# Transformer layer with causal differential attention and a routed mixture of experts

A Trainium2 kernel in Tile, and a series of changes to it. Each change is traced through the code, then its result is given.

The kernel normalizes 1024 tokens, projects them head by head, and runs causal differential attention over 128-token tiles. It then applies the output projection, routes each token, and runs 16 experts in rounds of 140 rows each. Precision is kept by splitting operands into a high part, written by ScalarE, and a low part, written by VectorE or GpSimd, and summing the products in PSUM, with a last `tensor_reduce` on VectorE for the experts. Weights stream in through `raw` tiles, become `mH` and `mL` tiles, and are consumed by `products`; rows are gathered from `xn_dram` and added into `out` by indirect DMA. The code enters `tc.manual_schedule()`, and the traces take the work of each engine in its written order; the slots of the tile pools hold a writer back until the earlier tile's readers have finished.

## The inputs

The reference program's inputs, by name, type and shape:

~~~text
x: float32 [1, 1024, 1024]
norm_mix: float32 [1, 1024]
norm_ffn: float32 [1, 1024]
da_w_in: float32 [1, 1024, 3072]
da_q_norm: float32 [1, 64]
da_k_norm: float32 [1, 64]
da_lambda_q1: float32 [1, 64]
da_lambda_k1: float32 [1, 64]
da_lambda_q2: float32 [1, 64]
da_lambda_k2: float32 [1, 64]
da_subln: float32 [1, 128]
da_w_out: float32 [1, 1024, 1024]
nsa_w_in: float32 [0, 1024, 1840]
nsa_q_norm: float32 [0, 64]
nsa_k_norm: float32 [0, 3, 64]
nsa_cmp_pos: float32 [0, 2, 32, 64]
nsa_cmp_w1: float32 [0, 2, 2048, 256]
nsa_cmp_w2: float32 [0, 2, 256, 64]
nsa_w_out: float32 [0, 1024, 1024]
gdn_w_in: float32 [0, 1024, 4112]
gdn_conv_w: float32 [0, 4, 3072]
gdn_a_log: float32 [0, 8]
gdn_dt_bias: float32 [0, 8]
gdn_out_norm: float32 [0, 128]
gdn_w_out: float32 [0, 1024, 1024]
lru_w_in: float32 [0, 1024, 2048]
lru_conv_w: float32 [0, 4, 1024]
lru_conv_b: float32 [0, 1024]
lru_w_a: float32 [0, 4, 256, 256]
lru_b_a: float32 [0, 1024]
lru_w_x: float32 [0, 4, 256, 256]
lru_b_x: float32 [0, 1024]
lru_lambda: float32 [0, 1024]
lru_w_out: float32 [0, 1024, 1024]
moe_w_group: float32 [1, 1024, 4]
moe_b_group: float32 [1, 4]
moe_w_router: float32 [1, 1024, 16]
moe_b_router: float32 [1, 16]
moe_w_gate: float32 [1, 16, 1024, 512]
moe_w_up: float32 [1, 16, 1024, 512]
moe_w_down: float32 [1, 16, 512, 1024]
~~~

## The kernel

This version passes the check below. Parts that the changes do not touch are left out, as marked.

~~~python
from contextlib import ExitStack
import concourse.bass as bass
import concourse.tile as tile
from concourse import mybir
from concourse._compat import with_exitstack
F32 = mybir.dt.float32
F32R = mybir.dt.float32r
BF = mybir.dt.bfloat16
I32 = mybir.dt.int32
AF = mybir.ActivationFunctionType
OP = mybir.AluOpType
AX = mybir.AxisListType
PSUM = bass.MemoryType.PSUM
DRAM = bass.MemoryType.DRAM
T = 1024
D = 1024
H = 8
NT = T // 128
NK = D // 128
LAMBDA_INIT = 0.2
EPS = 1e-6
NE = 16
FE = 512
CAP = 140
REM = CAP - 128
XW = D + NE
RSQRT_MAGIC = 0x5F3759DF
@with_exitstack
def trunk_layer_kernel(ctx, tc, a, out, dbg=None):
    nc = tc.nc
    vec, act, pool, pe, sp = nc.vector, nc.scalar, nc.gpsimd, nc.tensor, nc.sync
    ctx.enter_context(tc.manual_schedule())
    cst = ctx.enter_context(tc.tile_pool(name="cst", bufs=1))
    dram = ctx.enter_context(tc.tile_pool(name="dram", bufs=1, space=DRAM))
    def f(ap):
        return ap.bitcast(F32)
    uid = [0]
    def rsqrt(src, n, pl, tag, eng=None, bufs=2):
        eng = eng or pool
        t = pl.tile([128, 2, n], F32, name="rs_" + tag, bufs=bufs)
        y, u = t[:, 0], t[:, 1]
        eng.tensor_scalar(y.bitcast(I32), src.bitcast(I32), -0.5, float(RSQRT_MAGIC), op0=OP.mult, op1=OP.add)
        for _ in range(3):
            eng.tensor_mul(u, y, y)
            if eng is pool:
                eng.tensor_mul(u, u, src)
                eng.tensor_scalar(u, u, -0.5, 1.5, op0=OP.mult, op1=OP.add)
                eng.tensor_mul(y, y, u)
            else:
                eng.scalar_tensor_tensor(u, u, -0.5, src, op0=OP.mult, op1=OP.mult)
                eng.scalar_tensor_tensor(y, u, 1.5, y, op0=OP.add, op1=OP.mult)
        return y
    ident = cst.tile([128, 128], F32, name="ident")
    pool.memset(ident, 0.0)
    pool.affine_select(ident, ident, pattern=[[1, 128]], compare_op=OP.not_equal, fill=1.0,
                       base=0, channel_multiplier=-1)
    o_dram = dram.tile([H - 2, 128, T], F32, name="o_dram")
    xn_dram = dram.tile([T, XW], F32, name="xn_dram")
    xin = a["x"].rearrange("b (t p) d -> (b t) p d", p=128)
    w_in = a["da_w_in"].rearrange("o (c p) (s h e) -> p (o c) s h e", p=128, s=3, h=H)
    big = ctx.enter_context(tc.tile_pool(name="big", bufs=8))
    wp = ctx.enter_context(tc.tile_pool(name="wp", bufs=11))
    def big_tile(shape, dt, name):
        return big.tile(shape, dt, name=name, tag="b8")
    def w_tile(shape, dt, name):
        return wp.tile(shape, dt, name=name, tag="w")
    rt = ctx.enter_context(tc.tile_pool(name="rt", bufs=1))
    wr = rt.tile([128, NK, 20], F32, name="wr")
    b20 = rt.tile([128, 20], F32, name="b20")
    gcol = rt.tile([128, NK], F32, name="gcol")
    ramp = rt.tile([128, 4], F32, name="ramp")
    before = rt.tile([128, 128], BF, name="before")
    ones = rt.tile([128, 128], BF, name="ones")
    slot1 = rt.tile([128, CAP], BF, name="slot1")
    tokp = rt.tile([128, NT, 4], BF, name="tokp")
    dump = rt.tile([128, 2], F32, name="dump")
    rmask = rt.tile([128, 4], F32, name="rmask")
    thr = rt.tile([128, 8], F32, name="thr")
    rank1 = rt.tile([128, NT, NE], F32, name="rank1")
    cnt1 = rt.tile([128, NE], F32, name="cnt1")
    ia = rt.tile([128, NE, 4], F32, name="ia")
    ir = rt.tile([128, 4, 4], F32, name="ir")
    gidx = rt.tile([128, NE + 4], I32, name="gidx")
    sidx = rt.tile([128, NE + 4], I32, name="sidx")
    nround = rt.tile([128, 1], I32, name="nround")
    def routing_constants():
# ... lines 87 to 103 left out
        pool.memset(rmask, 1.0)
        pool.affine_select(rmask, rmask, pattern=[[-REM, 4]], compare_op=OP.is_ge, fill=0.0,
                           base=0, channel_multiplier=1)
        pool.affine_select(rmask, rmask, pattern=[[REM, 4]], compare_op=OP.is_ge, fill=0.0,
                           base=REM - 1, channel_multiplier=-1)
        pool.iota(tokp[:, :, 0], pattern=[[1, NT]], base=0, channel_multiplier=0, **imp)
        pool.iota(tokp[:, :, 1], pattern=[[0, NT]], base=0, channel_multiplier=1, **imp)
# ... lines 111 to 113 left out
    def index_masks(t):
        pm = w_tile([128, NE * CAP], BF, "pm")
        def main(e):
            vec.tensor_scalar(pm[:, e * 128:e * 128 + 128], slot1[:, :128], rank1[:, t, e:e + 1], None,
                              op0=OP.is_equal)
        def rem():
            vec.tensor_tensor(pm[:, NE * 128:].rearrange("p (b j s) -> p b j s", b=4, j=4),
                              slot1[:, None, None, 128:].to_broadcast([128, 4, 4, REM]),
                              rank1[:, t].rearrange("p (j b) -> p b j", b=4)[:, :, :, None].to_broadcast([128, 4, 4, REM]),
                              op=OP.is_equal)
        return pm, [lambda: main(order[0]), rem] + [lambda e=e: main(e) for e in order[1:]]
    def index_add(t, pm, ps_pool, tag, first, part=None):
        ps = ps_pool.tile([128, NE + 4, 4], F32, name="ix", tag=tag, bufs=1)
        lo, hi = {None: (0, NE), 0: (0, 1), 1: (1, NE)}[part]
        for e in range(lo, hi):
            pe.matmul(ps[:, e], lhsT=pm[:, e * 128:e * 128 + 128], rhs=tokp[:, t], start=True, stop=True)
        if part != 1:
            for b in range(4):
                m = NE * 128 + b * 4 * REM
                pe.matmul(ps[:4 * REM, NE + b], lhsT=pm[:, m:m + 4 * REM], rhs=tokp[:, t], start=True, stop=True)
        if first:
            vec.tensor_copy(ia, ps[:, :NE])
            vec.tensor_copy(ir[:4 * REM], ps[:4 * REM, NE:])
        else:
            vec.tensor_add(ia[:, lo:hi], ps[:, lo:hi], ia[:, lo:hi])
            if part != 1:
                vec.tensor_add(ir[:4 * REM], ps[:4 * REM, NE:], ir[:4 * REM])
    def gather_index(lo, hi):
        src, p = (ia[:, lo:hi], 128) if hi <= NE else (ir, 4 * REM)
        u = rt.tile([128, NE], F32, name="ixu", bufs=2)[:p, :hi - lo]
        vec.scalar_tensor_tensor(u, src[:p, :, 0], 128.0, src[:p, :, 1], op0=OP.mult, op1=OP.add)
        vec.tensor_copy(gidx[:p, lo:hi], u)
    def scatter_index():
        for p, lo, n, src in ((128, 0, NE, ia), (4 * REM, NE, 4, ir)):
            u = rt.tile([128, 2, NE], F32, name="ixs", bufs=2)
            tok, d = u[:p, 0, :n], u[:p, 1, :n]
            vec.scalar_tensor_tensor(tok, src[:p, :, 0], 128.0, src[:p, :, 1], op0=OP.mult, op1=OP.add)
            vec.tensor_scalar(d, src[:p, :, 2], dump[:p, 1:2], dump[:p, 0:1], op0=OP.mult, op1=OP.add)
            vec.tensor_add(sidx[:p, lo:lo + n], tok, d)
    hT = {}
    es_ps, es_att = ExitStack(), ExitStack()
    if True:
        psS = es_ps.enter_context(tc.tile_pool(name="psS", bufs=2, space=PSUM))
        psQ = es_ps.enter_context(tc.tile_pool(name="psQ", bufs=1, space=PSUM))
        att = es_att.enter_context(tc.tile_pool(name="att", bufs=1))
        bias = att.tile([128, T], F32, name="bias")
# ... lines 160 to 163 left out
        W = {}
        WC = ((0, 3), (3, 6), (6, 8))
        def load_w(h):
            for j, (c0, c1) in enumerate(WC):
                if j < 2:
                    r = w_tile([128, 3, 384], F32, "wraw")
                else:
                    r = att.tile([128, 2, 384], F32, name="wraw2")
                for c in range(c0, c1):
                    sp.dma_start(r[:, c - c0].rearrange("p (s e) -> p s e", s=3), w_in[:, c, :, h, :])
                W["r", h, j] = r
        def split_w(h, c):
            j = c // 3
            if c % 3 == 0:
                W["H", h, j] = w_tile([128, 3, 384], F32R, "wH")
                W["L", h, j] = w_tile([128, 3, 384], F32R, "wL")
            wh, wl, r = W["H", h, j][:, c % 3], W["L", h, j][:, c % 3], W["r", h, j][:, c % 3]
            g = gm[:, c:c + 1]
            act.activation(wh, r, AF.Copy, scale=g)
            vec.scalar_tensor_tensor(wl, r, g, f(wh), op0=OP.mult, op1=OP.subtract)
        xt, RX = {}, {}
        def load_x(t):
            xt[t] = w_tile([128, D], F32, "xraw")
            sp.dma_start(xt[t], xin[t])
        def norm_x(tiles, eng):
            n = len(tiles)
            ss = att.tile([128, 2], F32, name="ssx", bufs=2)[:, :n]
            for i, t in enumerate(tiles):
                sq = att.tile([128, D], F32, name="sqx", tag="pdT", bufs=2)
                act.activation(sq, xt[t], AF.Square, accum_out=ss[:, i:i + 1])
            eng.tensor_scalar(ss, ss, 1.0 / D, EPS, op0=OP.mult, op1=OP.add)
            r = rsqrt(ss, n, att, f"x{n}", eng, 8)
            for i, t in enumerate(tiles):
                RX[t] = r[:, i:i + 1]
        def transpose_x(t):
# ... lines 199 to 201 left out
            if t % 2 and t < 4:
                p8 = psS.tile([128, NK, 128], F32, name="tp8", tag="sc")
            for g in range(2):
                ps = p8[:, 4 * g:4 * g + 4] if t % 2 and t < 4 else psQ.tile([128, 4, 128], F32, name="tp", bufs=2)
# ... lines 206 to 213 left out
        gm8 = att.tile([NK, 128], F32, name="gm8")
        sp.dma_start(gm8, a["norm_mix"].rearrange("o (c p) -> (o c) p", p=128))
        gm = att.tile([128, NK], F32, name="gm")
        gq = att.tile([128, 2], F32, name="gq")
        sub08 = cst.tile([128, 1], F32, name="sub08")
        nlam = cst.tile([128, 1], F32, name="nlam")
        AH, AL, KM, VV = {}, {}, {}, {}
        QK, SS = {}, {}
        LEAD = 4
        def qkv(h, t, part):
            if part == 0:
                if h == 0 and t < LEAD and t % 2:
                    qkv.ps = psQ.tile([128, 384], F32, name="qkv", tag="po", bufs=1)
                elif (8 * h + t >= LEAD and (t - LEAD) % NT in (0, 2)):
                    qkv.ps = psS.tile([128, 384], F32, name="qkv", tag="sc")
                else:
                    qkv.ps = psQ.tile([128, 384], F32, name="qkv", tag="qkv", bufs=1)
            ps = qkv.ps
            for c in range(4 * part, 4 * part + 4):
                for x, w in ((0, "H"), (0, "L"), (1, "H")):
                    pe.matmul(ps, lhsT=hT[t][:, x, c], rhs=W[w, h, c // 3][:, c % 3],
                              start=(c == 0 and x == 0 and w == "H"), stop=(c == 7 and x == 1))
            if part == 1:
                rs = RX[t]
                if t % 2 == 0:
                    QK[h, t // 2] = att.tile([128, 2, 4, 64], F32, name="qk", bufs=2)
                    SS[h, t // 2] = att.tile([128, 2, 4], F32, name="ssq", bufs=2)
                qk = QK[h, t // 2][:, t % 2]
                act.activation(qk.rearrange("p a b -> p (a b)"), ps[:, :256], AF.Copy, scale=rs)
                v = att.tile([128, 2, 128], F32R, name="vHL", bufs=13)
                vb = att.tile([128, 128], BF, name="vb", bufs=13)
# ... lines 245 to 247 left out
                sq = att.tile([128, 4, 64], F32, name="sqk")
# ... lines 249 to 251 left out
        QN = {}
        def qk_norm(h, p):
# ... lines 254 to 257 left out
            qn = att.tile([128, 2, 4, 2, 64], F32, name="qn")
# ... lines 259 to 262 left out
        def qk_transpose(h, p):
            qn = QN.pop((h, p))
            if p == 0:
                KM[h] = att.tile([128, 2, T], F32R, name="KM")
            ahp = att.tile([128, 2, 2, 128], F32R, name="AH", bufs=2)
            alp = att.tile([128, 2, 2, 128], F32R, name="AL", bufs=2)
            both = []
            for j in range(2):
                ps = psQ.tile([128, 4, 128], F32, name="tp", bufs=2)
# ... lines 272 to 283 left out
        S, SC, PDT, OU, SM = {}, {}, {}, {}, {}
        def scores(h, t):
            w = 128 * (t + 1)
            n = 1 if w <= 512 else 2
            wc = w // n
            st = [att.tile([128, T], F32, name=f"st{c}", bufs=2 - c) for c in range(2)]
            S[h, t] = st[0]
            if h not in SM:
                SM[h] = att.tile([128, NT, 4], F32, name="sm", bufs=2)
            sm = SM[h][:, t]
            nm = att.tile([128, 2], F32, name="nm", bufs=2)
            tiles = []
            for c in range(2):
                if n == 2 or c == 0:
                    p2 = psS.tile([128, 2, 512], F32, name="sc")
                ps = p2 if n == 2 else p2[:, c:c + 1]
                tiles.append(ps)
                for k in range(n):
# ... lines 302 to 305 left out
        def biased(h, t, c):
            st, sm, nm, tiles, n, wc, w = SC[h, t]
            sv = st[c][:, :w].rearrange("p (n w) -> p n w", n=n)
            bv = bias[:, T - w:].rearrange("p (n w) -> p n w", n=n)
            vec.tensor_tensor_reduce(sv, tiles[c][:, :n, :wc], bv, -1.0, 3e38, OP.add, OP.min, nm[:, c:c + 1])
        def expo(h, t, c):
            st, sm, nm, tiles, n, wc, w = SC[h, t]
            act.activation(st[c][:, :w], st[c][:, :w], AF.Exp, scale=-1.0, bias=nm[:, c:c + 1],
                           accum_out=sm[:, c:c + 1])
        def combine(h, t):
            st, sm, nm, tiles, n, wc, w = SC.pop((h, t))
            vec.reciprocal(sm[:, 2:3], sm[:, 1:2])
            vec.scalar_tensor_tensor(sm[:, 3:4], sm[:, 0:1], nlam, sm[:, 2:3], op0=OP.mult, op1=OP.mult)
            vec.scalar_tensor_tensor(st[0][:, :w], st[1][:, :w], sm[:, 3:4], st[0][:, :w],
                                     op0=OP.mult, op1=OP.add)
        def pd_transpose(h, t):
            st = S.pop((h, t))
            ph = att.tile([128, NT, 128], F32R, name="pdH", tag="pdT", bufs=2)
            pl = att.tile([128, NT, 128], BF, name="pdL", bufs=2)
            PDT[h, t] = ph, pl
            for g in range(0, t + 1, 4):
                n = min(4, t + 1 - g)
                ps = psQ.tile([128, 4, 128], F32, name="tp", tag="po" if t < 4 else "tp", bufs=1 if t < 4 else 2)
# ... lines 329 to 332 left out
        def pv(h, t):
            if h not in OU:
                OU[h] = {}, att.tile([128, NT], F32, name="sso", bufs=2)
            ou, sso = OU[h]
            if t % 4 == 0:
                ou[t // 4] = att.tile([128, 4, 128], F32, name="ou", bufs=3)
            ph, pl = PDT.pop((h, t))
            ps = psQ.tile([128, 2, 128], F32, name="po", bufs=1)
# ... lines 341 to 353 left out
            sq = att.tile([128, 128], F32, name="sqo")
            act.activation(sq, o, AF.Square, accum_out=sso[:, t:t + 1])
        ON = {}
        def o_norm(h):
            ou, sso = OU[h]
            sm = SM.pop(h)
            e = att.tile([128, 2, NT], F32, name="epso")
# ... lines 361 to 367 left out
        def o_transpose(h):
            ou, sso = OU.pop(h)
            oT = att.tile([128, T], F32, name="oT")
            for g in range(2):
                ps = psQ.tile([128, 4, 128], F32, name="tp", bufs=2)
# ... lines 373 to 382 left out
        def load_gain():
            R["gain"] = w_tile([128, D], F32, "gffn")
            g = a["norm_ffn"]
            sp.dma_start(R["gain"], bass.AP(tensor=g.tensor, offset=g.offset, ap=[[0, 128], [1, D]]))
        def load_wout(k):
            wo["r", k] = w_tile([128, 2, 512], F32, "woraw")
            c, d = 2 * (k % 4), 512 * (k // 4)
            sp.dma_start(wo["r", k], w_out[:, c:c + 2, d:d + 512])
        def split_wout(k):
            wo[k] = big_tile([128, 2, 2, 512], F32R, "wo")
            r = wo.pop(("r", k))
            act.activation(wo[k][:, 0], r, AF.Copy)
            vec.tensor_sub(wo[k][:, 1], r, f(wo[k][:, 0]))
        def load_o(t):
            ORAW[t] = att.tile([128, H - 2, 128], F32, name="oraw")
            sp.dma_start(ORAW[t], o_view[:, :H - 2, t * 128:(t + 1) * 128])
        def load_res(t):
            xr[t] = w_tile([128, D], F32, "xres")
            sp.dma_start(xr[t], xin[t])
        def prep_o(t):
            oh = w_tile([128, H, 128], F32R, "oH")
            r = ORAW.pop(t)
            ol = w_tile([128, H, 128], F32R, "oL")
            for dst, src in ((slice(0, H - 2), r), (slice(H - 2, H - 1), ON[H - 2][:, None, t * 128:(t + 1) * 128])):
                act.activation(oh[:, dst], src, AF.Copy)
                vec.tensor_sub(ol[:, dst], src, f(oh[:, dst]))
            ot[t] = oh, ol
        def o_norm1(t):
            ou, sso = OU[H - 1]
            s0 = SM[H - 1][:, t, 0:1]
            e = att.tile([128, 2], F32, name="eps1", bufs=2)
# ... lines 414 to 420 left out
        def o_transpose1(t):
            ou, sso = OU[H - 1]
            oh, ol = ot[t]
            ps = psQ.tile([128, 4, 128], F32, name="tp", bufs=2)
            pe.transpose(ps[:, 0], ou[t // 4][:, t % 4], ident)
            act.activation(oh[:, H - 1], ps[:, 0], AF.Copy, scale=sub08)
            vec.scalar_tensor_tensor(ol[:, H - 1], ps[:, 0], sub08, f(oh[:, H - 1]),
                                     op0=OP.mult, op1=OP.subtract)
        def out_proj(t, half, c0=0, c1=NK):
            if c0 == 0:
                if t < 4 or half == 0:
                    out_proj.ps = psQ.tile([128, 512], F32, name="op", tag="qkv", bufs=1)
                else:
                    out_proj.ps = psS.tile([128, 512], F32, name="op", tag="sc")
            ps = out_proj.ps
            oh, ol = ot[t]
            hs = slice(512 * half, 512 * half + 512)
            for c in range(c0, c1):
                for o, w in ((oh, 0), (oh, 1), (ol, 0)):
                    pe.matmul(ps, lhsT=o[:, c], rhs=wo[4 * half + c // 2][:, w, c % 2],
                              start=(c == 0 and o is oh and w == 0), stop=(c == NK - 1 and o is ol))
            if c1 == NK:
                vec.tensor_add(xr[t][:, hs], ps, xr[t][:, hs])
        R = {}
        def square(t, half=None):
            if t not in R:
                R[t] = w_tile([128, XW], F32, "xn"), rt.tile([128, 2], F32, name="ss2", bufs=2)
            xn, ss = R[t]
            cs, k = (slice(0, D), 0) if half is None else (slice(512 * half, 512 * half + 512), half)
            junk = xn[:, cs] if half is None else R["T", t][0][:, 4:].rearrange("p a b -> p (a b)")
            act.activation(junk, xr[t][:, cs], AF.Square, accum_out=ss[:, k:k + 1])
        def residual(t):
# ... lines 453 to 462 left out
        def times_gain(t, x, q):
            pool.tensor_mul(R[t][0][:, :D].rearrange("p (c q) -> p c q", q=128)[:, :, q], x[:, :, q],
                            R["gain"].rearrange("p (q c) -> p c q", c=NK)[:, :, q])
        def route_x(t, halves=(0, 1)):
            if 0 in halves:
                if t < 5:
                    xT = att.tile([128, NK, 128], F32, name="x2T", tag="pdT", bufs=2)
                else:
                    xT = w_tile([128, NK, 128], F32, "x2T")
                R["T", t] = xT, psS.tile([128, NK, 128], F32, name="tp8", tag="sc")
# ... lines 473 to 477 left out
        def logits(t, c0=0, c1=NK):
            if c0 == 0:
                R["l", t] = psQ.tile([128, 32], F32, name="lg", tag="tp", bufs=2)
            for c in range(c0, c1):
                pe.matmul(R["l", t][:, :20], lhsT=R["T", t][0][:, c], rhs=wr[:, c], start=(c == 0), stop=(c == NK - 1))
        fill = []
        class Interleaved:
            def __getattr__(self, name):
                def call(*args, **kw):
                    r = getattr(nc.vector, name)(*args, **kw)
                    if fill:
                        fill.pop(0)()
                    return r
                return call
        def flush():
            while fill:
                fill.pop(0)()
        def route(t):
            if t >= 0:
                logits(t)
                route_b(t)
            flush()
        iv = Interleaved()
        def first_of(eq, name):
            w = rt.tile([128, 5], F32, name=name, bufs=2)
            iv.tensor_tensor_reduce(w[:, :4], eq, ramp, 1.0, 0.0, OP.mult, OP.max, w[:, 4:5])
            iv.tensor_scalar(w[:, :4], w[:, :4], w[:, 4:5], None, op0=OP.is_equal)
            return w[:, :4]
        def route_b(t):
# ... lines 507 to 509 left out
            lg = rt.tile([128, 20], F32, name="lg", bufs=2)
            iv.scalar_tensor_tensor(lg, ps[:, :20], rs, b20, op0=OP.mult, op1=OP.add)
            if t < NT - 1:
                act.activation(xn[:, :D].rearrange("p (c q) -> p q c", q=128), x2.rearrange("p (q c) -> p q c", c=NK),
                               AF.Copy, scale=rs)
                times_gain(t, xn[:, :D].rearrange("p (c q) -> p c q", q=128), slice(0, 128))
            else:
                act.activation(xn[:, :D], xn[:, :D], AF.Copy, scale=rs)
                sp.dma_start(xn_dram[t * 128:(t + 1) * 128, :D], xn[:, :D])
            l16 = lg[:, 4:].rearrange("p (g e) -> p g e", g=4)
            s = rt.tile([128, 8], F32, name="rs", bufs=2)
            e4 = rt.tile([128, 4], F32, name="e4", bufs=2)
            eq = rt.tile([128, 4], F32, name="eq", bufs=2)
            m = rt.tile([128, 4, 4], F32, name="mx4", bufs=2)
            k = rt.tile([128, 4, 4, 4], F32, name="k16", bufs=2)
            o1, o2, l2, c = (k[:, i] for i in range(4))
            sel = rt.tile([128, 4, 4], BF, name="sel", bufs=2)
            rampb = ramp[:, None, :].to_broadcast([128, 4, 4])
            def wide(x):
                return x[:, :, None].to_broadcast([128, 4, 4])
            iv.tensor_reduce(s[:, 0:1], lg[:, :4], axis=AX.X, op=OP.max, negate=True)
            iv.tensor_reduce(m[:, 0], l16, axis=AX.X, op=OP.max)
            act.activation(e4, lg[:, :4], AF.Exp, bias=s[:, 0:1], accum_out=s[:, 1:2])
            iv.tensor_scalar(eq, lg[:, :4], s[:, 0:1], 0.0, op0=OP.add, op1=OP.is_equal)
            iv.tensor_tensor(o1, l16, wide(m[:, 0]), op=OP.is_equal)
            og = first_of(eq, "og")
            iv.tensor_mul(o1, o1, rampb)
            iv.tensor_reduce(m[:, 1], o1, axis=AX.X, op=OP.max)
            iv.tensor_tensor(o1, o1, wide(m[:, 1]), op=OP.is_equal)
            iv.scalar_tensor_tensor(l2, o1, -1e30, l16, op0=OP.mult, op1=OP.add)
            iv.tensor_reduce(m[:, 2], l2, axis=AX.X, op=OP.max)
            iv.tensor_tensor(o2, l2, wide(m[:, 2]), op=OP.is_equal)
            iv.tensor_sub(m[:, 3], m[:, 2], m[:, 0])
            iv.tensor_mul(o2, o2, rampb)
            iv.tensor_tensor_reduce(e4, og, m[:, 3], 1.0, 0.0, OP.mult, OP.add, s[:, 3:4])
            iv.tensor_reduce(m[:, 1], o2, axis=AX.X, op=OP.max)
            act.activation(s[:, 4:5], s[:, 3:4], AF.Exp)
            iv.reciprocal(s[:, 2:3], s[:, 1:2])
# ... lines 548 to 557 left out
            if t < NT - 1:
                sp.dma_start(xn_dram[t * 128:(t + 1) * 128], xn)
            else:
                sp.dma_start(xn_dram[t * 128:(t + 1) * 128, D:], xn[:, D:])
            R[t] = sel.rearrange("p g e -> p (g e)")
        def route_r(t):
            sv = R.pop(t)
            ps = psQ.tile([128, 32], F32, name="rk", tag="tp", bufs=2)
            pe.matmul(ps[:, :16], lhsT=before, rhs=sv, start=True, stop=True)
            pe.matmul(ps[:, 16:], lhsT=ones, rhs=sv, start=True, stop=True)
            r = rt.tile([128, NE], F32, name="rk1", bufs=2)
# ... lines 569 to 572 left out
            fill.extend(todo)
        def route_i(t, part=None, tag="po"):
            index_add(t, R["pm", t], psQ, tag, t == 0, part)
        def load_params():
            load_params.lqk = lqk = w_tile([128, 4, 64], F32, "lqk")
            with nc.allow_non_contiguous_dma(reason="small vectors"):
                for i, n in enumerate(("da_lambda_q1", "da_lambda_k1", "da_lambda_q2", "da_lambda_k2")):
                    sp.dma_start(lqk[:, i], bass.AP(tensor=a[n].tensor, offset=a[n].offset, ap=[[0, 128], [1, 64]]))
                for i, n in enumerate(("da_q_norm", "da_k_norm")):
                    for s in range(2):
                        sp.dma_start(gq[64 * s:64 * s + 64, i:i + 1], a[n].rearrange("o d -> d o"))
                sp.dma_start(sub08, a["da_subln"].rearrange("o d -> d o"))
        def lambda_and_gains():
            ld = att.tile([128, 2], F32, name="ld")
# ... lines 587 to 600 left out
        ps = psQ.tile([128, 4, 128], F32, name="tp", bufs=2)
# ... lines 602 to 607 left out
        def on(f_, g, *args):
            if 0 <= g < NT * H:
                f_(g // NT, g % NT, *args)
        def on1(f_, t, *args):
            if 0 <= t < NT:
                f_(t, *args)
        E0, LATE = NT * H - LEAD, 5
        def more_tokens(q):
            if q + 2 < NT:
                transpose_x(q + 2)
                for tiles in {0: [(2, 3)], 1: [(4, 5)], 3: [(6, 7)]}.get(q, ()):
                    norm_x(tiles, pool)
                if q + 5 < NT:
                    load_x(q + 5)
        def crossings(g, h, t):
            if g % 2 and 0 <= g + 1 < NT * H:
                qk_transpose((g + 1) // NT, (g + 1) % NT // 2)
            if t == (4 if h < H - 1 else 3) and 0 < h < H:
                o_transpose(h - 1)
        for g in range(-LEAD, E0 + LATE):
# ... lines 628 to 644 left out
            if 0 <= h < H - 1:
                if h == 0:
                    chunks = {0: (0, 1), 1: (2,), 2: (3, 4), 3: (5, 6, 7)}.get(t, ())
                else:
                    chunks = {0: (3,), 1: (4,), 2: (5,), 3: (6, 7)}.get(t, ())
                for c in chunks:
# ... lines 651 to 660 left out
            if e >= 0:
                on1(route_x, e - 1)
                on1(route_i, e - 3)
                on1(route_r, e - 2)
                on1(prep_o, e + 1)
# ... lines 666 to 680 left out
            if q % 2 and q < NT * H:
                qk_norm(q // NT, q % NT // 2)
            if t == (1 if h < H - 1 else 0) and 0 < h < H:
                o_norm(h - 1)
            if q > 0:
# ... lines 686 to 707 left out
        def late(e):
            out_proj(e, 0, 0, 4)
            route_x(e - 1)
            route_i(e - 3)
            route_r(e - 2)
            flush()
# ... lines 714 to 723 left out
        def last(start):
            t = NT - 1
            out_proj(t, 0, 0, 4)
            route_x(t - 1)
            route_i(t - 3)
            route_r(t - 2)
            flush()
            out_proj(t, 0, 4, NK)
            start(0)
            route(t - 1)
            start(1)
            out_proj(t, 1, 0, 4)
            route_x(t, (0,))
            square(t, 0)
            xn, ss = R[t]
            pool.tensor_scalar(ss[:, 0:1], ss[:, 0:1], 1.0 / D, EPS, op0=OP.mult, op1=OP.add)
            x2 = xr[t].rearrange("p (q c) -> p c q", c=NK)
            times_gain(t, x2, slice(0, 64))
            start(2)
            route_i(t - 2)
            out_proj(t, 1, 4, NK)
            square(t, 1)
            logits(t, 0, 4)
            route_x(t, (1,))
            logits(t, 4)
            residual(t)
            times_gain(t, x2, slice(64, 128))
            route_r(t - 1)
            iv.scalar_tensor_tensor(ss[:, 1:2], ss[:, 1:2], 1.0 / D, ss[:, 0:1], op0=OP.mult, op1=OP.add)
            R[t] = xn, rsqrt(ss[:, 1:2], 1, rt, "x2", iv)
            start(3)
            route_b(t)
            start(4)
            flush()
            route_i(t - 1)
            route_r(t)
            fill.pop(0)()
            fill.pop(0)()
            route_i(t, 0)
            gather_index(0, 1)
            gather_index(NE, NE + 4)
            start(5)
            flush()
            route_i(t, 1, "qkv")
            gather_index(1, NE)
            scatter_index()
# ... lines 770 to 774 left out
    wg = a["moe_w_gate"].rearrange("o e (p c) f -> p (o e) c f", p=128)
    wu = a["moe_w_up"].rearrange("o e (p c) f -> p (o e) c f", p=128)
    wd = a["moe_w_down"].rearrange("o e (c p) d -> p (o e) c d", p=128)
    def moe_round(index):
        with ExitStack() as es:
            mo = es.enter_context(tc.tile_pool(name="mo", bufs=1))
            tiles = [(0, 0), (0, 1)]
            for n in range(NE - 1):
                tiles += [(n, 2), (n, 3), (n + 1, 0), (n + 1, 1), (n, 4), (n, 5)]
            tiles[-2:-2] = [(NE - 1, 2), (NE - 1, 3)]
            tiles += [(NE - 1, 4), (NE - 1, 5)]
            LA, NR = 4, 5
            raw, WH, WL, X, Y, HX, XR, YR = {}, {}, {}, {}, {}, {}, {}, {}
            def load(g):
                if g >= len(tiles):
                    return
                n, k = tiles[g]
                e = order[n]
                r = mo.tile([128, 4, 512], F32, name="raw", bufs=5)
                raw[g] = r
                if k < 4:
                    sp.dma_start(r, (wg, wu)[k // 2][:, e, 4 * (k % 2):4 * (k % 2) + 4])
                else:
                    sp.dma_start(r, wd[:, e, :, 512 * (k - 4):512 * (k - 4) + 512])
            def split_h(g):
                if g < len(tiles):
                    WH[g] = big_tile([128, 4, 512], F32R, "mH")
                    act.activation(WH[g], raw[g], AF.Copy)
            def split_l(g):
                if g < len(tiles):
                    for i, eng in enumerate((pool, vec)):
                        split_half(g, i, eng)
            def split_half(g, i, eng):
                if i == 0:
                    WL[g] = mo.tile([128, 4, 512], BF, name="mL", bufs=4)
                cs = slice(2 * i, 2 * i + 2)
                eng.tensor_sub(WL[g][:, cs], raw[g][:, cs], f(WH[g])[:, cs])
            def ahead(g):
                split_h(g + LA + 1)
                split_l(g + LA)
                load(g + LA + 4)
            def gather(n):
                e = order[n]
                x = w_tile([128, XW], F32, "xg")
                pool.indirect_dma_start(out=x, out_offset=None, in_=xn_dram[:, :],
                                        in_offset=bass.IndirectOffsetOnAxis(ap=gidx[:, e:e + 1], axis=0))
                X["g", n] = x
            def gather_rem(b):
                x = w_tile([128, XW], F32, "xgr")
                pool.indirect_dma_start(out=x[:4 * REM], out_offset=None, in_=xn_dram[:, :],
                                        in_offset=bass.IndirectOffsetOnAxis(ap=gidx[:4 * REM, NE + b:NE + b + 1], axis=0))
                X["gr", b] = x
            def xpose_rem(b):
                x = X["gr", b]
                p = ps.tile([128, NK, 4 * REM], F32, name="tp", bufs=2)
                for c in range(NK):
                    pe.transpose(p[:, c], x[:4 * REM, c * 128:(c + 1) * 128], ident[:4 * REM, :4 * REM])
                xr = mo.tile([128, NK, 4 * REM], F32, name="xr")
                act.activation(xr, p, AF.Copy)
                cr = mo.tile([128, 5], F32, name="cr", bufs=2)
                vec.tensor_tensor_reduce(cr[:4 * REM, :4], x[:4 * REM, D + b::4], rmask[:4 * REM], 1.0, 0.0,
                                         OP.mult, OP.add, cr[:4 * REM, 4:5])
                XR[b] = xr, cr
            def xpose(n):
                x = X["g", n]
                xT = mo.tile([128, NK, 2, CAP], F32R, name="xT", bufs=2)
                xb = mo.tile([128, NK, CAP], BF, name="xb", bufs=2)
                tp = []
                for g in range(2):
                    tp.append(ps.tile([128, 4, 128], F32, name="tp", bufs=2))
                    for k in range(4):
                        c = 4 * g + k
                        pe.transpose(tp[g][:, k], x[:, c * 128:(c + 1) * 128], ident)
                def rest():
                    for g in range(2):
                        gs = slice(4 * g, 4 * g + 4)
                        act.activation(xT[:, gs, 0, :128], tp[g], AF.Copy)
                        vec.tensor_sub(xT[:, gs, 1, :128], tp[g], f(xT[:, gs, 0, :128]))
                    b, j = divmod(n, 4)
                    r = XR[b][0][:, :, REM * j:REM * j + REM]
                    act.activation(xT[:, :, 0, 128:], r, AF.Copy)
                    vec.tensor_sub(xT[:, :, 1, 128:], r, f(xT[:, :, 0, 128:]))
                    vec.tensor_copy(xb, f(xT[:, :, 0]))
                    X["T", n] = xT, xb
                return rest
            def products(g, res, rhs, rb, c0, nc_):
                wh, wl = WH.pop(g), WL.pop(g)
                def high(i, c):
                    pe.matmul(res[i // 2][:, i % 2, :2 * CAP], lhsT=wh[:, c - c0, 128 * i:128 * i + 128],
                              rhs=rhs[:, c].rearrange("p a b -> p (a b)"),
                              start=(c == 0), stop=(c == nc_ - 1), skip_group_check=True)
                def low(i, c):
                    pe.matmul(res[i // 2][:, i % 2, :CAP], lhsT=wl[:, c - c0, 128 * i:128 * i + 128], rhs=rb[:, c],
                              start=False, stop=False, skip_group_check=True)
                for j in range(0, 4, 2):
                    for i in range(j, j + 2):
                        for c in range(c0, c0 + 3):
                            high(i, c)
                    for i in range(j, j + 2):
                        for c in range(c0, c0 + 4):
                            low(i, c)
                    for i in range(j, j + 2):
                        high(i, c0 + 3)
            def results():
                return [ps.tile([128, 2, 512], F32, name="gu", bufs=3) for _ in range(2)]
            def sums(res):
                return [p[:, :, :2 * CAP].rearrange("p i (h n) -> p i n h", h=2) for p in res]
            pos, done_h, done_l = [0], [LA + 1], [LA]
            def prepare(g):
                lead = LA - (g >= 48)
                r = (g - 2) % 6
                while done_l[0] <= g + lead + [0, 0, 0, 0, 0, 0][r]:
                    if done_h[0] <= done_l[0]:
                        split_h(done_h[0])
                        done_h[0] += 1
                    split_l(done_l[0])
                    load(done_l[0] + NR)
                    done_l[0] += 1
                while done_h[0] <= g + lead + 1 + [0, 0, 0, 0, 0, -1][r]:
                    split_h(done_h[0])
                    done_h[0] += 1
            def half(res, rhs, rb, c0, nc_, behind=None):
                g = pos[0]
                pos[0] += 1
                products(g, res, rhs, rb, c0, nc_)
                if behind:
                    behind()
                prepare(g)
            GT = {}
            def gate(n):
                def silu():
                    GT[n] = []
                    for p in sums(res):
                        gt = mo.tile([128, 2, CAP], F32, name="gt", bufs=2)
                        vec.tensor_reduce(gt, p, axis=AX.X, op=OP.add)
                        act.activation(gt, gt, AF.Silu)
                        GT[n].append(gt)
# ... lines 912 to 915 left out
            def up(n, first, second):
                def hidden():
                    if b:
                        b()
                    HX[n] = hx, hb = w_tile([128, 4, 2, CAP], F32R, "hx"), mo.tile([128, 4, CAP], BF, name="hb", bufs=2)
                    for i, p in enumerate(sums(res)):
                        ut = mo.tile([128, 2, CAP], F32, name="ut", bufs=2)
# ... lines 923 to 929 left out
                res = results()
                a_ = first() if first else None
                half(res, xT, xb, 0, NK, a_)
                b = second() if second else None
                half(res, xT, xb, 4, NK, hidden)
            def down(n, q, first=None):
                def out_():
                    if a_:
                        a_()
                    for i, p in enumerate(sums(res)):
                        vec.tensor_reduce(Y[n][:, 4 * q + 2 * i:4 * q + 2 * i + 2], p, axis=AX.X, op=OP.add)
                if q == 0:
                    Y[n] = w_tile([128, NK, CAP], F32, "yT")
                res = results()
                a_ = first() if first else None
                half(res, *HX[n], 0, 4, out_)
            def finish(n):
                b, j = divmod(n, 4)
                y = Y.pop(n)
                if j == 0:
                    YR[b] = mo.tile([128, NK, 4, REM], F32, name="yr", bufs=2)
                pool.tensor_copy(YR[b][:, :, j], y[:, :, 128:])
                return add(lambda c: y[:, c, :128], 128, order[n], X["g", n][:, D + order[n]:D + order[n] + 1])
            def finish_rem(b):
                yr = YR.pop(b)
                return add(lambda c: yr[:, c].rearrange("p a b -> p (a b)"), 4 * REM, NE + b, XR[b][1][:4 * REM, 4:5])
            def add(part, m, col, cw):
                tp = []
                for g in range(2):
                    tp.append(ps.tile([128, 4, 128], F32, name="tp", bufs=2))
                    for k in range(4):
                        pe.transpose(tp[g][:m, k], part(4 * g + k), ident)
                def rest():
                    yo = w_tile([128, D], F32, "yo")
                    for g in range(2):
                        act.activation(yo[:m, 512 * g:512 * g + 512], tp[g][:m].rearrange("p a b -> p (a b)"), AF.Copy,
                                       scale=cw)
                    pool.indirect_dma_start(out=out[:, :], out_offset=bass.IndirectOffsetOnAxis(ap=sidx[:m, col:col + 1], axis=0),
                                            in_=yo[:m], in_offset=None, compute_op=OP.add)
                return rest
            def start(part):
                if part == 0:
                    split_h(0)
                elif part == 1:
                    split_half(0, 0, pool)
                    split_half(0, 1, pool)
                    load(0 + NR)
                    split_h(1)
                elif part == 2:
                    split_h(2)
                elif part == 3:
                    split_half(1, 0, pool)
                    split_half(1, 1, pool)
                    load(1 + NR)
                    split_h(3)
                    split_h(4)
                    split_half(2, 0, pool)
                elif part == 4:
                    split_half(2, 1, pool)
                    load(2 + NR)
                else:
                    gather(0)
                    gather_rem(0)
            for g in range(NR):
                load(g)
            index(start)
            split_l(3)
            load(3 + NR)
            gather(1)
            ps = es.enter_context(tc.tile_pool(name="psm", bufs=1, space=PSUM))
            xpose_rem(0)
            xpose(0)()
            for g in range(4, LA):
                split_l(g)
                load(g + NR)
                split_h(g + 1)
            def after(n):
                if n % 4 == 1 and n > 1:
                    finish_rem(n // 4 - 1)()
                if n % 4 == 2 and n + 2 < NE:
                    xpose_rem(n // 4 + 1)
            gate(0)
            for n in range(NE - 1):
                up(n, lambda: xpose(n + 1), (lambda: finish(n - 1)) if n else None)
                if n + 2 < NE:
                    gather(n + 2)
# ... lines 1016 to 1028 left out
    def general_rounds():
        mx = rt.tile([128, 10], F32, name="mx")
        vec.tensor_reduce(mx[:, 0:1], cnt1, axis=AX.X, op=OP.max)
        vec.tensor_scalar(mx[:, 1:9], thr, 1.0, mx[:, 0:1], op0=OP.add, op1=OP.is_lt)
        vec.tensor_reduce(mx[:, 9:10], mx[:, 1:9], axis=AX.X, op=OP.add)
        vec.tensor_copy(nround, mx[:, 9:10])
        n = nc.values_load(nround[0:1, 0:1], min_val=0, max_val=8)
        with tc.For_i(0, n):
            vec.tensor_scalar(rank1, rank1, -float(CAP), None, op0=OP.add)
            moe_round(next_index)
    def next_index(start):
        with tc.tile_pool(name="psi", bufs=1, space=PSUM) as psi:
# ... lines 1041 to 1047 left out
        scatter_index()
        for part in range(6):
            start(part)
    def first_index(start):
        for e in range(LATE + 1, NT - 1):
            late(e)
        last(start)
    moe_round(first_index)
    general_rounds()
_INS = ["x", "norm_mix", "norm_ffn", "da_w_in", "da_q_norm", "da_k_norm", "da_lambda_q1", "da_lambda_k1",
        "da_lambda_q2", "da_lambda_k2", "da_subln", "da_w_out", "moe_w_group", "moe_b_group", "moe_w_router",
        "moe_b_router", "moe_w_gate", "moe_w_up", "moe_w_down"]
def kernel(**inputs):
# ... lines 1061 to 1065 left out
    for name in _INS:
        v = _np.ascontiguousarray(inputs[name])
        arrays[f"in_{name}_dram"] = v
        aps[name] = nc.dram_tensor(f"in_{name}_dram", v.shape, mybir.dt.from_np(v.dtype), kind="ExternalInput").ap()
    out = nc.dram_tensor("out_0_dram", (T + 128, D), F32, kind="ExternalOutput").ap()
# ... lines 1071 to 1075 left out
~~~

## The check

Each version is built for the chip and then run in the instruction-level simulator with its race detector on. The run must end, and the outputs must be finite and agree with the reference within bounds. A version can fail by a data race (a PSUM bank conflict among them), a semaphore race, a deadlock, NaN or inf, wrong values, a read of memory that it has not written, or a refusal by the build. The simulator fills memory that was never written with NaN and refuses most reads of bytes that still belong to an earlier tile. Tile gives a tile its slot at its first write; tiles of one tag take their slots in the order in which the code first writes them, while other ready work may be reordered; a deadlock over slots is found when the kernel is built.

## Change 1, to the kernel above

~~~diff
--- before.py
+++ after.py
@@ -739,8 +739,8 @@
             pool.tensor_scalar(ss[:, 0:1], ss[:, 0:1], 1.0 / D, EPS, op0=OP.mult, op1=OP.add)
             x2 = xr[t].rearrange("p (q c) -> p c q", c=NK)
             times_gain(t, x2, slice(0, 64))
+            route_i(t - 2)
             start(2)
-            route_i(t - 2)
             out_proj(t, 1, 4, NK)
             square(t, 1)
             logits(t, 0, 4)
@@ -972,24 +972,23 @@
                     split_h(0)
                 elif part == 1:
                     split_half(0, 0, pool)
-                    split_half(0, 1, pool)
+                elif part == 2:
+                    split_half(0, 1, vec)
                     load(0 + NR)
-                    split_h(1)
-                elif part == 2:
-                    split_h(2)
                 elif part == 3:
+                    for g in range(1, 4):
+                        split_h(g)
                     split_half(1, 0, pool)
                     split_half(1, 1, pool)
+                elif part == 4:
                     load(1 + NR)
-                    split_h(3)
                     split_h(4)
                     split_half(2, 0, pool)
-                elif part == 4:
                     split_half(2, 1, pool)
-                    load(2 + NR)
                 else:
                     gather(0)
                     gather_rem(0)
+                    load(2 + NR)
             for g in range(NR):
                 load(g)
             index(start)
@@ -997,8 +996,9 @@
             load(3 + NR)
             gather(1)
             ps = es.enter_context(tc.tile_pool(name="psm", bufs=1, space=PSUM))
+            rest = xpose(0)
             xpose_rem(0)
-            xpose(0)()
+            rest()
             for g in range(4, LA):
                 split_l(g)
                 load(g + NR)
~~~

The change moves `route_i(t - 2)` ahead of `start(2)`, redistributes the splits and loads among the parts of `start`, and issues the transposes of `xpose(0)` before `xpose_rem(0)` and its `rest()`. Two things are to be checked: whether each `load` in `start` takes a `raw` slot whose readers can finish, and whether `xpose_rem(0)` can get a `tp` slot between `xpose(0)` and `rest()`.

Tag `raw` has five slots, filled by tiles 0 to 4 before `index(start)`. `load(0 + NR)` in part 2 needs the slot of `raw[0]`, whose readers are `split_h(0)`, `split_half(0, 0, pool)` and, just above the load, `split_half(0, 1, vec)`. `load(1 + NR)` in part 4 follows the splits of tile 1 in part 3. `load(2 + NR)` in the last part follows the low splits of tile 2 in part 4. Every load has its slot's readers ahead of it.

`xpose(0)` transposes into `tp[0]` and `tp[1]`, the only two `tp` slots of `psm`, and their only readers are in `rest()`. `xpose_rem(0)` then asks for a third `tp` tile, `p`, so its first `pe.transpose` waits for `rest()` to read one of the two. On ScalarE, `act.activation(xr, p, AF.Copy)` is written ahead of the copies in `rest()`, and the Trainium skill (PSUM — Partial Sum Buffer) gives that engine a strict FIFO queue. The `xr` copy waits for `p`, `p` for a slot, and the slot for copies behind `xr`: a circle.

Verdict: it deadlocks.

Result: the version deadlocked.

~~~text
DeadlockException: Deadlock detected!
Tile tp_8911 (needed by I-8912, InstMatmult from kernel.py::831) is waiting for a slot of tag 'tp' (without tag= or offset=, a tile's tag is its name) of pool 'psm' (bufs=2); all of that tag's slots are held by tp_8901, tp_8906.
Tile mL_8965 (needed by I-8966, InstTensorTensor from kernel.py::811) is waiting for a slot of tag 'mL' (without tag= or offset=, a tile's tag is its name) of pool 'mo' (bufs=4); all of that tag's slots are held by mL_8607, mL_8728, mL_8782, mL_8887.
Tile raw_8968 (needed by I-8969, InstDMACopy from kernel.py::796) is waiting for a slot of tag 'raw' (without tag= or offset=, a tile's tag is its name) of pool 'mo' (bufs=5); all of that tag's slots are held by raw_8284, raw_8658, raw_8778, raw_8840, raw_8890.
[cut]
~~~

## Change 2, to the kernel above

~~~diff
--- before.py
+++ after.py
@@ -879,20 +879,13 @@
                 return [ps.tile([128, 2, 512], F32, name="gu", bufs=3) for _ in range(2)]
             def sums(res):
                 return [p[:, :, :2 * CAP].rearrange("p i (h n) -> p i n h", h=2) for p in res]
-            pos, done_h, done_l = [0], [LA + 1], [LA]
+            pos, ready = [0], [LA]
             def prepare(g):
-                lead = LA - (g >= 48)
-                r = (g - 2) % 6
-                while done_l[0] <= g + lead + [0, 0, 0, 0, 0, 0][r]:
-                    if done_h[0] <= done_l[0]:
-                        split_h(done_h[0])
-                        done_h[0] += 1
-                    split_l(done_l[0])
-                    load(done_l[0] + NR)
-                    done_l[0] += 1
-                while done_h[0] <= g + lead + 1 + [0, 0, 0, 0, 0, -1][r]:
-                    split_h(done_h[0])
-                    done_h[0] += 1
+                while ready[0] <= g + max(2, int(4.9 - 0.02 * g)):
+                    split_l(ready[0])
+                    split_h(ready[0] + 1)
+                    load(ready[0] + NR)
+                    ready[0] += 1
             def half(res, rhs, rb, c0, nc_, behind=None):
                 g = pos[0]
                 pos[0] += 1
@@ -990,6 +983,7 @@
                 else:
                     gather(0)
                     gather_rem(0)
+                    load(2 + NR)
             for g in range(NR):
                 load(g)
             index(start)
~~~

The change replaces the two counters of `prepare` with one, `ready`, under a lead that shrinks with `g`, and adds `load(2 + NR)` to the last part of `start`. Two things are to be checked: whether `WH` and `WL` of every tile are written before `products` pops them, and whether the `raw` slots can serve the loads that `start` now issues.

Before the first `half`, `start` and `split_l(3)` have issued `WL` 0 to 3 and `WH` 0 to 4, and `ready` begins at 4. `half` calls `products` for `g`, then `prepare(g)`. The lead is 4 at first and 3 later, over 96 tiles, so `prepare(g)` leaves `WL` written through at least `g + 3` and `WH` through `g + 4`. `split_l(ready[0])` reads the `WH` that `start` or the previous pass wrote. After `products` frees `WL[g]`, tiles `g + 1` to `g + 4` at most hold the four `mL` slots, and at most five `mH` tiles sit on eight `b8` slots. Every pop finds its tile.

`load(2 + NR)` now stands in parts 4 and 5, so tile 7 is loaded twice and `raw[7]` names the second copy. At the second call the five slots hold tiles 3, 4, 5, 6 and the first copy of 7. That copy has no reader; its slot needs only its own DMA to finish. Afterwards each `load(ready[0] + NR)` follows `split_l(ready[0])`, the last reader of the slot it takes.

Verdict: it passes the check.

Result: the version passed the check.

## Change 3, on top of change 2

~~~diff
--- before.py
+++ after.py
@@ -739,8 +739,8 @@
             pool.tensor_scalar(ss[:, 0:1], ss[:, 0:1], 1.0 / D, EPS, op0=OP.mult, op1=OP.add)
             x2 = xr[t].rearrange("p (q c) -> p c q", c=NK)
             times_gain(t, x2, slice(0, 64))
+            route_i(t - 2)
             start(2)
-            route_i(t - 2)
             out_proj(t, 1, 4, NK)
             square(t, 1)
             logits(t, 0, 4)
@@ -826,7 +826,10 @@
                 X["gr", b] = x
             def xpose_rem(b):
                 x = X["gr", b]
-                p = ps.tile([128, NK, 4 * REM], F32, name="tp", bufs=2)
+                if b == 0:
+                    p = ps.tile([128, NK, 4 * REM], F32, name="tp0", tag="gu", bufs=3)
+                else:
+                    p = ps.tile([128, NK, 4 * REM], F32, name="tp", bufs=2)
                 for c in range(NK):
                     pe.transpose(p[:, c], x[:4 * REM, c * 128:(c + 1) * 128], ident[:4 * REM, :4 * REM])
                 xr = mo.tile([128, NK, 4 * REM], F32, name="xr")
@@ -965,21 +968,19 @@
                     split_h(0)
                 elif part == 1:
                     split_half(0, 0, pool)
-                    split_half(0, 1, pool)
+                elif part == 2:
+                    split_half(0, 1, vec)
                     load(0 + NR)
-                    split_h(1)
-                elif part == 2:
-                    split_h(2)
                 elif part == 3:
+                    for g in range(1, 4):
+                        split_h(g)
                     split_half(1, 0, pool)
                     split_half(1, 1, pool)
+                elif part == 4:
                     load(1 + NR)
-                    split_h(3)
                     split_h(4)
                     split_half(2, 0, pool)
-                elif part == 4:
                     split_half(2, 1, pool)
-                    load(2 + NR)
                 else:
                     gather(0)
                     gather_rem(0)
@@ -991,8 +992,9 @@
             load(3 + NR)
             gather(1)
             ps = es.enter_context(tc.tile_pool(name="psm", bufs=1, space=PSUM))
+            rest = xpose(0)
             xpose_rem(0)
-            xpose(0)()
+            rest()
             for g in range(4, LA):
                 split_l(g)
                 load(g + NR)
~~~

The change moves `route_i(t - 2)` ahead of `start(2)`, redistributes the work of `start`, issues `xpose(0)` before `xpose_rem(0)` and `rest()`, and puts the tile of `xpose_rem(0)` under tag `gu`. Two things are to be checked: whether each `load` in `start` follows the splits that free its `raw` slot, and whether `xpose_rem(0)` obtains its PSUM slot without waiting on `rest()`.

Tiles 0 to 4 hold the five `raw` slots when `start` begins. `split_h(0)`, `split_half(0, 0, pool)` and `split_half(0, 1, vec)` precede `load(0 + NR)` in part 2. Part 3 reads tile 1 three times before `load(1 + NR)` in part 4. Part 3 also issues `split_h(2)`, part 4 both low halves of tile 2, and the one `load(2 + NR)` left is in the last part. Each load thus follows its slot's three readers, and tiles 3 to 7 are held at the end. `WH` 0 to 4 and, with `split_l(3)`, `WL` 0 to 3 are still issued before the first `prepare`, where `ready` is 4. The moved `route_i(t - 2)` touches none of these tiles.

`xpose(0)` takes both `tp` slots, read only in `rest()`. `p` of `xpose_rem(0)` goes under `gu`, where all three slots are empty, so its transposes need nothing from `rest()`. ScalarE's copy of `p` to `xr` comes next and completes; behind it `rest()` reads `tp[0]`, `tp[1]` and `XR[0]`. The `gu` slot is free again after the `xr` copy, for the pairs of `results()`.

Verdict: it passes the check.

Result: the version passed the check.

## Change 4, on top of change 2

~~~diff
--- before.py
+++ after.py
@@ -739,8 +739,8 @@
             pool.tensor_scalar(ss[:, 0:1], ss[:, 0:1], 1.0 / D, EPS, op0=OP.mult, op1=OP.add)
             x2 = xr[t].rearrange("p (q c) -> p c q", c=NK)
             times_gain(t, x2, slice(0, 64))
+            route_i(t - 2)
             start(2)
-            route_i(t - 2)
             out_proj(t, 1, 4, NK)
             square(t, 1)
             logits(t, 0, 4)
@@ -991,8 +991,9 @@
             load(3 + NR)
             gather(1)
             ps = es.enter_context(tc.tile_pool(name="psm", bufs=1, space=PSUM))
+            rest = xpose(0)
             xpose_rem(0)
-            xpose(0)()
+            rest()
             for g in range(4, LA):
                 split_l(g)
                 load(g + NR)
~~~

The change moves `route_i(t - 2)` ahead of `start(2)` and issues the transposes of `xpose(0)` before `xpose_rem(0)`, with `rest()` after both. Two things are to be checked: whether the two `tp` slots suffice for the tiles first written before `rest()` runs, and whether `index_add` for `t - 2` finds its `pm` tile complete and its `po` slot free at the earlier point.

In `xpose(0)` the loop `for g in range(2)` writes two `tp` tiles of four transposes each, and tag `tp` in `psm` has `bufs=2`. Only `rest()` reads them. `xpose_rem(0)` comes next and allocates `p` as `name="tp", bufs=2`, a third tile. PE cannot write `p` until a slot is released, which needs ScalarE's `act.activation(xT[:, gs, 0, :128], tp[g], AF.Copy)` and VectorE's `tensor_sub` after it. ScalarE meets `act.activation(xr, p, AF.Copy)` first in written order, and its queue is strict FIFO by the Trainium skill (PSUM — Partial Sum Buffer). So PE waits for ScalarE's later copy, and ScalarE waits for PE's `p`. Three tiles on two slots close the circle.

`route_r(t - 2)` and the `flush()` behind it stand earlier in `last`, so the masks of `t - 2` are issued before either position. Tag `po` was drained by the VectorE adds of `route_i(t - 3)`, and `start(2)` is only `split_h(2)`, which touches neither. This place holds; the build still stops at `p`.

Verdict: it deadlocks.

Result: the version deadlocked.

~~~text
DeadlockException: Deadlock detected!
Tile tp_8913 (needed by I-8914, InstMatmult from kernel.py::831) is waiting for a slot of tag 'tp' (without tag= or offset=, a tile's tag is its name) of pool 'psm' (bufs=2); all of that tag's slots are held by tp_8903, tp_8908.
Tile mL_8967 (needed by I-8968, InstTensorTensor from kernel.py::811) is waiting for a slot of tag 'mL' (without tag= or offset=, a tile's tag is its name) of pool 'mo' (bufs=4); all of that tag's slots are held by mL_8607, mL_8726, mL_8735, mL_8889.
Tile raw_8972 (needed by I-8973, InstDMACopy from kernel.py::796) is waiting for a slot of tag 'raw' (without tag= or offset=, a tile's tag is its name) of pool 'mo' (bufs=5); all of that tag's slots are held by raw_8284, raw_8610, raw_8729, raw_8842, raw_8892.
[cut]
~~~
